# Transformer layer: MLA and sparse attention heads, then a gated SiLU FFN

A Trainium2 kernel in Tile, and a series of changes to it. Each change is traced through the code, then its result is given.

program() lists weight blocks and attention steps in one fixed order, and layer_kernel dispatches each step in turn. Stream loads a block into a wraw tile and, unless it is a w1k or w1v block, splits it into a rounded part whi on the scalar engine and a remainder wlo on the vector engine, with three slots for each; matmuls add three products of such parts. NSA head pairs go through scores, transposes and value products into an O tile, MLA heads follow, the output projections add into x, and a feed-forward block ends the layer. PSUM offers two slots for ds, two for PT and one each for S0, S1 and O. The framework derives every wait and slot hand-over from the order in which the code writes and reads the tiles.

## The inputs

The reference program's inputs, by name, type and shape:

~~~text
x: float32 [1, 256, 2048]
attn_norm_g: float32 [1, 2048]
w_in: float32 [1, 2048, 2672]
mla_q_norm_g: float32 [1, 512]
mla_kv_norm_g: float32 [1, 256]
w_uq: float32 [1, 512, 1536]
w_uk: float32 [1, 256, 1024]
w_uv: float32 [1, 256, 1024]
cmp_pos_k: float32 [1, 32, 64]
cmp_pos_v: float32 [1, 32, 64]
w_cmp_k1: float32 [1, 2048, 128]
w_cmp_k2: float32 [1, 128, 64]
w_cmp_v1: float32 [1, 2048, 128]
w_cmp_v2: float32 [1, 128, 64]
w_o: float32 [1, 2048, 2048]
ffn_norm_g: float32 [1, 2048]
w_gate: float32 [1, 2048, 5632]
w_up: float32 [1, 2048, 5632]
w_down: float32 [1, 5632, 2048]
final_norm_g: float32 [2048]
~~~

## The kernel

This version passes the check below. Parts that the changes do not touch are left out, as marked.

~~~python
from contextlib import ExitStack
import numpy as np
import concourse.bass as bass
import concourse.tile as tile
from concourse import mybir
from concourse._compat import with_exitstack
F32 = mybir.dt.float32
F32R = mybir.dt.float32r
BF16 = mybir.dt.bfloat16
AF = mybir.ActivationFunctionType
ALU = mybir.AluOpType
AX = mybir.AxisListType
P = 128
S = 256
D = 2048
KD = D // P
FF = 5632
NF = FF // P
NFH = NF // 2
EPS = 1e-6
NEG = -1e30
C_Q, C_KV, C_KR, C_NQ = 0, 512, 768, 832
C_KC, C_VC, C_KS, C_VS, C_KW, C_VW, C_G = 1856, 1984, 2112, 2240, 2368, 2496, 2624
G1W = 880
KSW = 544
MLA_SCALE = 192.0 ** -0.5
NSA_SCALE = 0.125
def program():
    s = [("w", ("g1", k)) for k in range(KD)]
    def w(*keys):
        return [("w", k) for k in keys]
    def A(name, i):
        return [(name, i, 0), (name, i, 1)]
    s += [("rb0",)] + w(("q", 0, 0)) + [("gates",)] + w(("q", 0, 1), ("w1k", 0), ("q", 1, 0))
    s += [("rope_k",)] + w(("w1k", 1), ("q", 1, 1), ("w1v", 0), ("cq", 0, 0))
    s += [("ck",)] + w(("w1v", 1), ("cq", 0, 1))
    extra = [A("cq", 1), A("cq", 2), A("cq", 3), A("ckv", 0), A("ckv", 1), [("uk", 0)],
             [("uk", 1), ("uv", 0), ("uv", 1)], [("uq", 0), ("uq", 1), ("uq", 2)],
             [("woN", 0, 0), ("uq", 3), ("woN", 0, 1)]]
    after = {(0, 3): [("cv",)], (3, 0): [("ssq", "q")], (3, 3): [("rb", "q")],
             (5, 0): [("ssq", "kv")], (5, 1): [("rb", "kv")], (8, 0): [("rope", 0)], (8, 1): [("rope", 1)]}
    late = []
    for p in range(9):
        d = (A("q", p + 2) if p + 2 < 8 else []) + extra[p]
        if p < 8:
            s += [("qk", p, 0)]
        s += late
        late = []
        for i, k in enumerate(d):
            s += w(k)
            if i == 0 and p > 0:
                s += [("t", p - 1, 0), ("tc", p - 1)]
            if i == 1:
                if p < 8:
                    s += [("qk", p, 1)]
                if p > 0:
                    s += [("t", p - 1, 1)]
            if i == 2 and p > 0:
                s += [("pv", p - 1, 0)]
                late = [("pv", p - 1, 1), ("pvc", p - 1)]
            if i == 3:
                s += late[:1]
                late = late[1:]
            s += after.get((p, i), [])
    s += [("mqk", 0)] + late
    extra = [[("woN", 0, 2), ("woN", 0, 3)]]
    for dg in range(1, 4):
        extra += [([("uq", 3 + dg)] if dg < 3 else []) + [("woN", dg, 0), ("woN", dg, 1)],
                  [("woN", dg, 2), ("woN", dg, 3)]]
    for m in range(1, 8):
        d = extra[m - 1]
        s += w(d[0]) + [("mqk", m), ("mt", m - 1)] + w(*d[1:]) + [("mpv", m - 1)]
    s += [("mt", 7)] + w(("woM", 0, 0)) + [("mpv", 7)] + w(("woM", 0, 1), ("woM", 0, 2), ("woM", 0, 3))
    for dg in range(1, 4):
        s += w(("woM", dg, 0), ("woM", dg, 1)) + [("tp", dg - 1)] + w(("woM", dg, 2), ("woM", dg, 3))
    for h in range(2):
        for f in range(h * NFH, (h + 1) * NFH):
            if f == 0:
                s += w(("gate", 0, 0), ("up", 0, 0)) + [("tp", 3)] + w(("gate", 1, 0), ("up", 1, 0))
# ... lines 80 to 84 left out
def plan():
    return [k[1] for k in program() if k[0] == "w"]
def width(key):
    return G1W if key[0] == "g1" else 1024
class Stream:
    DMA_AHEAD = 3
    SPLIT_AHEAD = 2
    def __init__(self, nc, pool, order, src):
        self.nc, self.pool, self.order, self.src = nc, pool, order, src
        self.raw, self.done = {}, {}
        self.nd = self.ns = self.nu = 0
        self.cuts = {0: (0, 368, G1W)}
        self.apart = {}
    def _dma(self, upto):
        while self.nd < min(upto, len(self.order)):
            i = self.nd
            w = width(self.order[i])
            t = self.pool.tile([P, 1024], F32, tag="wraw", name=f"wraw{i}", bufs=self.DMA_AHEAD)
            cut = self.cuts.get(i, (0, w))
            for c0, c1 in zip(cut, cut[1:]):
                self.nc.sync.dma_start(t[:, c0:c1], self.src(i)[:, c0:c1])
            self.raw[i] = t
            self.nd += 1
    def _split(self, upto):
        nc = self.nc
        while self.ns < min(upto, len(self.order)):
            i = self.ns
            self._dma(i + 1)
            raw = self.raw.pop(i)
            if self.order[i][0] in ("w1k", "w1v"):
                self.done[i] = raw
            else:
                w = width(self.order[i])
                if i in self.apart:
                    hi, lo = (self.apart[i].tile([P, 1024], F32R, name=f"w{n}{i}") for n in ("hi", "lo"))
                else:
                    hi, lo = (self.pool.tile([P, 1024], F32R, tag=f"w{n}", name=f"w{n}{i}", bufs=3)
                              for n in ("hi", "lo"))
                cut = self.cuts.get(i, (0, w))
                for c0, c1 in zip(cut, cut[1:]):
                    nc.scalar.copy(hi[:, c0:c1], raw[:, c0:c1])
                    nc.vector.tensor_sub(lo[:, c0:c1], raw[:, c0:c1], hi[:, c0:c1].bitcast(F32))
                self.done[i] = (hi, lo)
            self.ns += 1
    def get(self, key):
        i = self.nu
        assert self.order[i] == key, (self.order[i], key)
        self.nu += 1
        self._dma(i + self.DMA_AHEAD)
        self._split(i + self.SPLIT_AHEAD)
        return self.done.pop(i)
@with_exitstack
def layer_kernel(ctx: ExitStack, tc: tile.TileContext, a: dict, out: bass.AP):
# ... lines 138 to 140 left out
    def wsrc(i):
        return a["g1"][i] if i < i_w else a["w"][i - i_w]
    cp = ctx.enter_context(tc.tile_pool(name="consts", bufs=1))
    wp = ctx.enter_context(tc.tile_pool(name="weights", bufs=1))
    W = Stream(nc, wp, order, wsrc)
    gcols = cp.tile([P, 38], F32, name="gcols")
    identb = cp.tile([P, P], BF16, name="identb")
    maskb = cp.tile([P, 2, P], BF16, name="maskb")
    cst1 = cp.tile([P, 544], F32, name="cst1")
    ident, maskf, w2 = cst1[:, 0:128], cst1[:, 128:256], cst1[:, 256:384]
    VM = cst1[:, 384:448].rearrange("p (t h c) -> p t h c", t=2, h=2)
    VV = cst1[:, 448:512].rearrange("p (t h c) -> p t h c", t=2, h=2)
    posk, posv = cst1[:, 512:528], cst1[:, 528:544]
    cst2 = cp.tile([P, 640], F32, name="cst2")
    perm, cosT, sinT = cst2[:, 0:128], cst2[:, 128:384], cst2[:, 384:640]
    dummy = cp.tile([P, 2], F32, name="dummy")
    half = cp.tile([P, 2], F32, name="half")
    ones = cp.tile([P, 1], F32, name="ones")
    x = cp.tile([P, 2, D], F32, name="x")
    RB = cp.tile([P, S], F32, name="RB")
    RBq = cp.tile([P, S], F32, name="RBq")
    RBkv = cp.tile([P, S], F32, name="RBkv")
    rstd = cp.tile([P, 4, 2], F32, name="rstd")
    ssq = cp.tile([P, 2, 2, 4], F32, name="ssq")
    gates = cp.tile([P, 2, 48], F32, name="gates")
    oT = cp.tile([P, 16, 2, S], F32R, name="oT")
# ... lines 167 to 170 left out
    def rms_rstd(dst, ss, n):
        nc.vector.tensor_scalar(dst, ss, 1.0 / n, EPS, op0=ALU.mult, op1=ALU.add)
        nc.gpsimd.tensor_tensor(dst, dst, half, op=ALU.pow)
    def bcast_rows(dst, col, ps):
        for t in range(2):
            nc.tensor.transpose(ps[:, t * P:(t + 1) * P], col[:, t:t + 1].to_broadcast([P, P]), ident)
        nc.scalar.copy(dst, ps[:, 0:S])
    def mmA(ps, hi, lo, act, start, stop):
        nc.tensor.matmul(ps[0:hi.shape[1], :], hi, act, start=start, stop=False)
        nc.tensor.matmul(ps[0:hi.shape[1], 0:S], lo, act[:, 0, :], start=False, stop=stop)
    def mm3(ps, hi, lo, act, start, stop):
        nc.tensor.matmul(ps, hi, act[:, 0, :], start=start, stop=False)
        nc.tensor.matmul(ps, hi, act[:, 1, :], start=False, stop=False)
        nc.tensor.matmul(ps, lo, act[:, 0, :], start=False, stop=stop)
    ps = ctx.enter_context(tc.tile_pool(name="ps", bufs=1, space=bass.MemoryType.PSUM))
    def bank(tag, name):
        return ps.tile([P, 512], F32, tag=tag, name=name, bufs=2 if tag in ("ds", "PT") else 1)
    def bank2(name):
        return ps.tile([P, 2, 512], F32, tag="S1", name=name)
# ... lines 190 to 192 left out
    hp = ctx.enter_context(tc.tile_pool(name="hT", bufs=1))
    ap = att.enter_context(tc.tile_pool(name="att", bufs=1))
    def square_sum(t, i):
        sq = ap.tile([P, 512], F32, tag="scr", name="sq", bufs=3)
        nc.scalar.activation(sq, x[:, t, i * 512:(i + 1) * 512], AF.Square, accum_out=ssq[:, 0, t, i:i + 1])
    def evac(pt, rb, name, rows=P, tag="u"):
        u = ap.tile([P, S], F32, tag=tag, name=f"u_{name}", bufs=2 if tag == "u" else 1)
        nc.vector.tensor_mul(u[:rows], pt[:rows, 0:S], rb[:rows])
        return u
    def evac2(pt, rb, name):
        u = ap.tile([P, 2, S], F32, tag="scr", name=f"u_{name}", bufs=3)
        nc.vector.tensor_mul(u, pt.rearrange("p (a c) -> p a c", a=2), rb[:, None, :].to_broadcast([P, 2, S]))
        return u
    hT = hp.tile([P, KD, 2, S], F32R, tag="big", name="hT")
    KS = [ap.tile([P, KSW], F32R, name=f"KS{g}") for g in range(2)]
    KA = [ap.tile([P, KSW], F32R, name=f"KA{g}") for g in range(2)]
# ... lines 209 to 212 left out
    cols = [(0, 128), (128, 256), (256, 368), (368, 496), (496, 624)]
    def after(dst):
        nc.gpsimd.tensor_copy(dst, lo[:, 0:1].bitcast(F32))
    xcs = {}
    for k in range(KD):
        if k in (0, 1, 6, 10):
            c0 = (k + 3) // 4 * 4 if k < 6 else k + 2
            t = xcs[c0] = ap.tile([P, 4, S], F32, tag="xt", name=f"xt{c0}", bufs=2)
# ... lines 221 to 257 left out
        for t in range(2):
            h_, l_ = hT[:, k, 0, t * P:(t + 1) * P], hT[:, k, 1, t * P:(t + 1) * P]
            nc.tensor.matmul(ps_v[t][:, 0:S], h_, hi[:, 624:880], start=st, stop=False)
            nc.tensor.matmul(ps_v[t][:, 0:S], h_, lo[:, 624:880], start=False, stop=False)
            nc.tensor.matmul(ps_v[t][:, 0:S], l_, hi[:, 624:880], start=False, stop=sp)
    assert next(steps) == ("rb0",)
    bcast_rows(RB, rstd[:, 0, :], bank("O", "ps_rb"))
    kc = evac(ps_k[0], RB, "kc")
    vc = evac(ps_k[1], RB, "vc")
    krg = evac(ps_k[2], RB, "krg", rows=112, tag="krg")
    def blocks_of(src, pos, name):
        t = ap.tile([P, 768], F32, tag="e", name=f"bl_{name}", bufs=4)
        bl = t[:, 0:512].rearrange("p (j g c) -> p j g c", j=16, g=2)
        k2 = t[:, 512:768].rearrange("p (g m) -> p g m", g=2)
        nc.gpsimd.memset(t[:, 0:512], 0.0)
        for g in range(2):
            for l in range(2):
                nc.scalar.copy(k2[64 * l:64 * l + 64, g, :], src[64 * g:64 * g + 64, l:S:2])
        for g in range(2):
            for j in (0, 8):
                nc.gpsimd.tensor_tensor(bl[:, j:j + 8, g, 0:15],
                                        k2[:, g, j:j + 120].rearrange("p (c l) -> p l c", l=8),
                                        pos[:, j:j + 8, None].to_broadcast([P, 8, 15]), op=ALU.add)
        return bl
    def put_keys(u, off, name):
        khi = ap.tile([P, S], F32R, tag="kh", name=f"kh_{name}")
        nc.scalar.copy(khi, u)
        kv = [t.rearrange("p (a c) -> p a c", a=2)[:, :, off:off + P] for t in KS]
        ka = [t.rearrange("p (a c) -> p a c", a=2)[:, :, off:off + P] for t in KA]
        for g in range(2):
            r = slice(64 * g, 64 * g + 64)
            hv = khi[r].bitcast(F32).rearrange("p (a c) -> p a c", a=2)
            uv = u[r].rearrange("p (a c) -> p a c", a=2)
            nc.vector.tensor_copy(kv[g][0:64], hv)
            nc.scalar.copy(kv[g][64:128], hv)
            nc.vector.tensor_sub(ka[g][0:64], uv, hv)
    bl = {"k": blocks_of(kc, posk, "k"), "v": blocks_of(vc, posv, "v")}
    put_keys(evac(ps_k[3], RB, "ks"), 0, "ks")
    put_keys(evac(ps_k[4], RB, "kw"), P, "kw")
    VH = ap.tile([P, 2, 4, 2, 64], F32R, name="VH")
    VL = ap.tile([P, 2, 4, 2, 64], F32R, name="VL")
    for t in range(2):
        vf = ap.tile([P, S], F32, tag="u", name=f"vf{t}", bufs=2)
        nc.vector.tensor_scalar(vf, ps_v[t][:, 0:S], rstd[:, 0, t:t + 1], None, op0=ALU.mult)
        vf4 = vf.rearrange("p (b c) -> p b c", b=4)
        nc.scalar.copy(VH[:, t, :, 0, :], vf4)
        nc.scalar.copy(VH[:, t, :, 1, :], VH[:, t, :, 0, :].bitcast(F32))
        nc.vector.tensor_sub(VL[:, t, :, 0, :], vf4, VH[:, t, :, 0, :].bitcast(F32))
        nc.vector.tensor_copy(VL[:, t, :, 1, :], VL[:, t, :, 0, :].bitcast(F32))
    def do_gates():
        gp = bank("S0", "ps_g")
        for t in range(2):
            nc.tensor.transpose(gp[:, t * P:t * P + 112], krg[0:112, t * P:(t + 1) * P], ident[0:112, 0:112])
        nc.scalar.activation(gates, gp[:, 0:S].rearrange("p (t c) -> p t c", t=2)[:, :, 64:112], AF.Exp, scale=-1.0)
        nc.vector.tensor_scalar(gates, gates, 1.0, None, op0=ALU.add)
        nc.vector.reciprocal(gates, gates)
    VCS = [ap.tile([80, 2, 64], F32R, name=f"VCS{g}") for g in range(2)]
    PCT = [ap.tile([80, 512], F32R, name=f"PCT{i}") for i in range(2)]
# ... lines 316 to 318 left out
    def compress_hidden(which, j, w):
# ... lines 320 to 324 left out
        if j == 1:
            e = ap.tile([P, 32], F32, tag="he", name=f"he{which}")
            hs = ap.tile([P, 32], F32, tag="hs" + which, name=f"hs{which}")
            hid = st["h" + which][:, 0:32]
            nc.scalar.activation(e, hid, AF.Exp, scale=-1.0)
            nc.vector.tensor_scalar(e, e, 1.0, None, op0=ALU.add)
            nc.vector.reciprocal(e, e)
            nc.vector.tensor_mul(hs, hid, e)
            st["hs" + which] = hs
    def compress_keys():
        o = st["hk"][:, 256:512]
        nc.tensor.matmul(o[0:64, 0:32], w2[:, 0:64], st["hsk"], start=True, stop=True)
        for g in range(2):
            src = o[0:64, 16 * g:16 * g + 16]
            nc.scalar.copy(KS[g][0:64, 256:272], src)
            nc.scalar.copy(KS[g][64:128, 256:272], src)
            nc.vector.tensor_sub(KA[g][0:64, 256:272], src, KS[g][0:64, 256:272].bitcast(F32))
    def compress_values():
        o = st["hv"][:, 256:512]
        for g in range(2):
            nc.tensor.matmul(o[0:16, 64 * g:64 * g + 64], st["hsv"][:, 16 * g:16 * g + 16], w2[:, 64:128],
                             start=True, stop=True)
        for g in range(2):
            src = o[0:16, 64 * g:64 * g + 64]
            for r in (0, 64):
                for d in range(2):
                    nc.scalar.copy(VCS[g][r:r + 16, d, :], src)
            for d in range(2):
                nc.vector.tensor_sub(VCS[g][32:48, d, :], src, VCS[g][0:16, d, :].bitcast(F32))
    def nsa_q(p, pt):
        qs = ap.tile([P, 2, S], F32R, tag="qs", name=f"qs{p}", bufs=2)
        qa = ap.tile([P, 2, S], F32R, tag="qa", name=f"qa{p}", bufs=2)
        nc.gpsimd.dma_start(qa[64:70], a["augq"][:, 2 * p:2 * p + 2, :])
        u = evac(pt, RB, f"q{p}")
        nc.scalar.copy(qs[0:64, 0, :], u[0:64])
        nc.scalar.copy(qs[64:128, 1, :], u[64:128])
        nc.vector.tensor_sub(qs[64:128, 0, :], u[0:64], qs[0:64, 0, :].bitcast(F32))
        nc.vector.tensor_sub(qs[0:64, 1, :], u[64:128], qs[64:128, 1, :].bitcast(F32))
        nc.gpsimd.tensor_copy(qa[0:64, 0, :], qs[0:64, 0, :].bitcast(F32))
        nc.scalar.copy(qa[0:64, 1, :], qs[64:128, 1, :].bitcast(F32))
        st["q", p] = qs, qa
    def nsa_scores(p, hh):
        g, h = p // 4, 2 * p + hh
        qs, qa = st["q", p]
        if hh == 0:
            st["sc", p] = ap.tile([P, 2, 2, 16], F32, tag="sc", name=f"sc{p}", bufs=2)
        sc = st["sc", p]
        s0 = bank("S0", f"s0_{h}")
        s1 = bank2(f"s1_{h}")
        q0, q1 = slice(0, P), slice(P, S)
# ... lines 375 to 382 left out
        nm = ap.tile([P, 2, 2], F32, tag="nm", name=f"nm{h}", bufs=2)
        ls = ap.tile([P, 2, 2], F32, tag="ls", name=f"ls{h}", bufs=2)
# ... lines 385 to 387 left out
        nc.vector.tensor_reduce(nm[:, 1, :], v1, axis=AX.XY, op=ALU.max)
        nc.vector.tensor_scalar(nm, nm, -NSA_SCALE, None, op0=ALU.mult)
        nc.vector.tensor_add(sc[:, 0, hh, :], s0[:, 256:272], VM[:, 0, 0, :])
        nc.vector.tensor_add(sc[:, 1, hh, :], s1[:, 0, 256:272], VM[:, 1, 0, :])
        e = ap.tile([P, 768], F32, tag="e", name=f"e{h}", bufs=4)
        for r in range(2):
            nc.scalar.activation(e[:, r * P:(r + 1) * P], v0[:, r, :], AF.Exp, bias=nm[:, 0, r:r + 1],
                                 scale=NSA_SCALE, accum_out=ls[:, 0, r:r + 1])
        for r in range(2):
            ev = e[:, S + r * S:S + (r + 1) * S].rearrange("p (b k) -> p b k", b=2)
            nc.scalar.activation(ev, v1[:, r, :, :], AF.Exp, bias=nm[:, 1, r:r + 1],
                                 scale=NSA_SCALE, accum_out=ls[:, 1, r:r + 1])
        nc.vector.reciprocal(ls, ls)
        nc.vector.tensor_mul(ls, ls, gates[:, :, 3 * h + 1:3 * h + 3])
        for r in range(2):
            w = e[:, r * P:(r + 1) * P]
            nc.vector.tensor_scalar(w, w, ls[:, 0, r:r + 1], None, op0=ALU.mult)
            w = e[:, S + r * S:S + (r + 1) * S]
            nc.vector.tensor_scalar(w, w, ls[:, 1, r:r + 1], None, op0=ALU.mult)
        st["e", p, hh] = e
        if hh == 1:
            mc = ap.tile([P, 2, 2], F32, tag="mc", name=f"mc{p}", bufs=2)
            lc = ap.tile([P, 2, 2], F32, tag="lc", name=f"lc{p}", bufs=2)
            nc.vector.tensor_reduce(mc, sc, axis=AX.X, op=ALU.max)
            nc.gpsimd.tensor_tensor(sc, sc, mc[:, :, :, None].to_broadcast([P, 2, 2, 16]), op=ALU.subtract)
            nc.scalar.activation(sc, sc, AF.Exp, scale=NSA_SCALE)
            nc.vector.tensor_reduce(lc, sc, axis=AX.X, op=ALU.add)
            nc.vector.reciprocal(lc, lc)
            nc.vector.tensor_mul(lc, lc, gates[:, :, 6 * p:6 * p + 6:3])
            nc.gpsimd.tensor_tensor(sc, sc, VV, op=ALU.mult)
            nc.gpsimd.tensor_tensor(sc, sc, lc[:, :, :, None].to_broadcast([P, 2, 2, 16]), op=ALU.mult)
    def nsa_transpose(p, r):
        ph = ap.tile([P, 2, 384], F32R, tag="ph", name=f"ph{p}_{r}", bufs=2)
        pl = ap.tile([P, 2, 384], F32R, tag="pl", name=f"pl{p}_{r}", bufs=2)
        for hh in range(2):
            pt = bank("PT", f"pt{p}_{r}_{hh}")
            e = st["e", p, hh]
            for i, c in enumerate((r * P, S + r * S, S + r * S + P)):
                nc.tensor.transpose(pt[:, i * P:(i + 1) * P], e[:, c:c + P], ident)
            nc.scalar.copy(ph[:, hh, :], pt[:, 0:384])
            nc.vector.tensor_sub(pl[:, hh, :], pt[:, 0:384], ph[:, hh, :].bitcast(F32))
        st["pt", p, r] = ph, pl
    def nsa_pv(p, r):
        g = p // 4
        if r == 0:
            st["o"] = ps.tile([P, 2, S], F32, tag="O", name=f"o{p}")
# ... lines 434 to 439 left out
            oo = o if c == 0 else o[:, :, P:S]
            nc.tensor.matmul(oo, vh, ph[:, :, cs], start=r == 0 and c == 0, stop=False)
            nc.tensor.matmul(oo, vl, ph[:, :, cs], start=False, stop=False)
            nc.tensor.matmul(oo, vh, pl[:, :, cs], start=False, stop=False)
    def cmp_transpose(p):
        sc = st["sc", p]
        pc = bank("O", f"pc{p}")
        for hh in range(2):
            for t in range(2):
                nc.tensor.transpose(pc[0:16, hh * S + t * P:hh * S + (t + 1) * P], sc[:, t, hh, :], ident)
        q = PCT[p % 2]
        nc.scalar.copy(q[0:16, :], pc[0:16, :])
        nc.vector.tensor_copy(q[32:48, :], q[0:16, :].bitcast(F32))
        nc.vector.tensor_sub(q[64:80, :], pc[0:16, :], q[0:16, :].bitcast(F32))
    def cmp_pv(p):
        g, o = p // 4, st["o"]
        nc.tensor.matmul(o, VCS[g].rearrange("p a d -> p (a d)"), PCT[p % 2].rearrange("p (a c) -> p a c", a=2),
                         start=False, stop=True)
        for hh in range(2):
            rr = slice(64 * hh, 64 * hh + 64)
            nc.scalar.copy(oT[rr, 8 + p, 0, :], o[rr, hh, :])
            nc.vector.tensor_sub(oT[rr, 8 + p, 1, :], o[rr, hh, :], oT[rr, 8 + p, 0, :].bitcast(F32))
    cqT = ap.tile([P, 4, 2, S], F32R, name="cqT")
    ckvT = ap.tile([P, 2, 2, S], F32R, tag="xt", name="ckvT", bufs=2)
    sqs = ap.tile([P, 2, S], F32, tag="xt", name="sqs", bufs=2)
    KRH = ap.tile([P, S], F32R, name="KRH")
    KRL = ap.tile([P, S], F32R, name="KRL")
    QR = oT[:, 4:8]
    def split(dh, dl, u, eng=nc.vector):
        nc.scalar.copy(dh, u)
        eng.tensor_sub(dl, u, dh.bitcast(F32))
    def latent(pt, dst, i, gi, name):
        u = evac(pt, RB, name)
        g = gcols[:, gi:gi + 1]
        if i == 0:
            nc.scalar.activation(sqs[:, 0, :], u, AF.Square)
        else:
            nc.scalar.activation(sqs[:, 1, :], u, AF.Square)
            nc.vector.tensor_add(sqs[:, 0, :], sqs[:, 0, :], sqs[:, 1, :])
        nc.scalar.activation(dst[:, i, 0, :], u, AF.Copy, scale=g)
        nc.vector.scalar_tensor_tensor(dst[:, i, 1, :], u, g, dst[:, i, 0, :].bitcast(F32),
                                       op0=ALU.mult, op1=ALU.subtract)
    def latent_sum(name):
        which, n = (1, 512) if name == "q" else (2, 256)
        sp = bank("ds", f"ps_ss{name}")
        for t in range(2):
            nc.tensor.matmul(sp[:, t:t + 1], sqs[:, 0, t * P:(t + 1) * P], ones, start=True, stop=True)
        rms_rstd(rstd[:, which, :], sp[:, 0:2], n)
    def latent_rows(name):
        which, rb = (1, RBq) if name == "q" else (2, RBkv)
        bcast_rows(rb, rstd[:, which, :], bank("ds", f"ps_rb{name}"))
    def rope_key():
        rp = bank("S0", "ps_ropek")
        nc.tensor.matmul(rp[0:64, 0:S], perm[0:64, 0:64], krg[0:64], start=True, stop=True)
        t = ap.tile([P, S], F32, tag="u", name="rt_k", bufs=2)
        nc.vector.tensor_mul(t[0:64], rp[0:64, 0:S], sinT[0:64])
        nc.gpsimd.tensor_mul(krg[0:64], krg[0:64], cosT[0:64])
        nc.gpsimd.tensor_add(t[0:64], krg[0:64], t[0:64])
        split(KRH[0:64], KRL[0:64], t[0:64])
        nc.scalar.copy(KRH[64:128], KRH[0:64].bitcast(F32))
        nc.vector.tensor_copy(KRL[64:128], KRL[0:64].bitcast(F32))
    def rope_queries(j):
# ... lines 502 to 516 left out
    def mla_scores(m):
# ... lines 518 to 529 left out
        nm = ap.tile([P, 2, 2], F32, tag="nm", name=f"mnm{m}", bufs=2)
        ls = ap.tile([P, 2, 2], F32, tag="ls", name=f"mls{m}", bufs=2)
# ... lines 532 to 534 left out
        e = ap.tile([P, 768], F32, tag="e", name=f"me{m}", bufs=4)
# ... lines 536 to 542 left out
    def mla_transpose(m):
        e = st["me", m]
        pt = bank("PT", f"mpt{m}")
        for i in range(3):
            nc.tensor.transpose(pt[:, i * P:(i + 1) * P], e[:, i * P:(i + 1) * P], ident)
        ph = ap.tile([P, 2, 384], F32R, tag="ph", name=f"mph{m}", bufs=2)
        pl = ap.tile([P, 2, 384], F32R, tag="pl", name=f"mpl{m}", bufs=2)
        split(ph[:, 0, :], pl[:, 0, :], pt[:, 0:384])
        st["mp", m] = ph, pl
    def mla_pv(m):
        ph, pl = st["mp", m]
        o = ps.tile([P, 2, S], F32, tag="O", name=f"mo{m}")
        mc = slice(m * P, (m + 1) * P)
        for c in range(2):
            cs = slice(0, S) if c == 0 else slice(S, 384)
            oo = o[:, 0, :] if c == 0 else o[:, 0, P:S]
            nc.tensor.matmul(oo, VMM[:, c, 0, mc], ph[:, 0, cs], start=c == 0, stop=False)
            nc.tensor.matmul(oo, VMM[:, c, 1, mc], ph[:, 0, cs], start=False, stop=False)
            nc.tensor.matmul(oo, VMM[:, c, 0, mc], pl[:, 0, cs], start=False, stop=c == 1)
        split(oT[:, m, 0, :], oT[:, m, 1, :], o[:, 0, :])
# ... lines 563 to 591 left out
    def w_uk(j, w):
        hi, lo = w
        for i in range(2):
            m = 4 * j + 2 * i
            pt = bank("ds", f"ps_kn{m}")
            for b in range(2):
                for k in range(2):
                    c = slice((4 * i + 2 * b + k) * P, (4 * i + 2 * b + k + 1) * P)
                    mm3(pt[:, b * S:(b + 1) * S], hi[:, c], lo[:, c], ckvT[:, k], k == 0, k == 1)
            u = evac2(pt, RBkv, f"kn{m}")
            split(KN[:, m:m + 2, 0, :], KN[:, m:m + 2, 1, :], u, nc.gpsimd)
    def w_uv(j, w):
        hi, lo = w
        for t in range(2):
            pt = bank("ds", f"ps_mv{j}{t}")
            for k in range(2):
                h_, l_ = ckvT[:, k, 0, t * P:(t + 1) * P], ckvT[:, k, 1, t * P:(t + 1) * P]
                wh, wl = hi[:, k * 512:(k + 1) * 512], lo[:, k * 512:(k + 1) * 512]
                nc.tensor.matmul(pt, h_, wh, start=k == 0, stop=False)
                nc.tensor.matmul(pt, h_, wl, start=False, stop=False)
                nc.tensor.matmul(pt, l_, wh, start=False, stop=k == 1)
            vf = ap.tile([P, 512], F32, tag="scr", name=f"mvf{j}{t}", bufs=3)
            cs = slice(j * 512, (j + 1) * 512)
            nc.scalar.activation(vf, pt, AF.Copy, scale=rstd[:, 2, t:t + 1])
            split(VMM[:, t, 0, cs], VMM[:, t, 1, cs], vf, nc.gpsimd)
    def w_uq(j, w):
        hi, lo = w
        pt = bank("ds" if j < 3 else "S0" if j == 3 else "PT", f"ps_uq{j}")
        for b in range(2):
            for k in range(4):
                c = slice((4 * b + k) * P, (4 * b + k + 1) * P)
                mm3(pt[:, b * S:(b + 1) * S], hi[:, c], lo[:, c], cqT[:, k], k == 0, k == 3)
        u = evac2(pt, RBq, f"uq{j}")
        if j < 2:
            st["qr", j] = u
        else:
            for b in range(2):
                m = 2 * (j - 2) + b
                qn = ap.tile([P, 2, S], F32R, tag="qa" if b else "qs", name=f"qn{m}", bufs=2)
                split(qn[:, 0, :], qn[:, 1, :], u[:, b, :])
                st["qn", m] = qn
    def w_o(key, w):
        name, dg, j = key
        hi, lo = w
        c0 = 2 * j + (8 if name == "woN" else 0)
        if j == 0:
            if dg % 2 == 0:
                st["wo"] = [bank("ds", f"{name}{dg}_{t}") for t in range(2)]
            else:
                b = bank2(f"{name}{dg}")
                st["wo"] = [b[:, 0, :], b[:, 1, :]]
        pts = st["wo"]
        for k in range(2):
            wh, wl = hi[:, k * 512:(k + 1) * 512], lo[:, k * 512:(k + 1) * 512]
            for t in range(2):
                h_, l_ = oT[:, c0 + k, 0, t * P:(t + 1) * P], oT[:, c0 + k, 1, t * P:(t + 1) * P]
                first, last = j == 0 and k == 0, j == 3 and k == 1
                nc.tensor.matmul(pts[t], h_, wh, start=first, stop=False)
                nc.tensor.matmul(pts[t], h_, wl, start=False, stop=False)
                nc.tensor.matmul(pts[t], l_, wh, start=False, stop=last)
        if j == 3:
            for t in range(2):
                xs = x[:, t, dg * 512:(dg + 1) * 512]
                nc.vector.tensor_add(xs, xs, pts[t])
            if name == "woM":
                for t in range(2):
                    square_sum(t, dg)
    KN = VMM = h2T = None
    for step in steps:
        op, args = step[0], step[1:]
        if op == "w":
            key = args[0]
            n = key[0]
            if n == "gate":
                break
            if n == "uk" and KN is None:
                big = hp.tile([P, KD, 2, S], F32R, tag="big", name="kn_v")
                KN = big[:, 0:8]
                VMM = big[:, 8:16].rearrange("p (t s a) h c -> p t s (a h c)", t=2, s=2)
            if n == "woM" and h2T is None:
                h2T = hp.tile([P, KD, 2, S], F32R, tag="big", name="h2T")
            w = W.get(key)
            if n in ("q", "cq", "ckv"):
                w_in_block(key, w)
            elif n in ("w1k", "w1v"):
                compress_hidden(n[2], key[1], w)
            elif n in ("woN", "woM"):
                w_o(key, w)
            else:
                {"uk": w_uk, "uv": w_uv, "uq": w_uq}[n](key[1], w)
        else:
            {"gates": do_gates, "rope_k": rope_key, "ck": compress_keys, "cv": compress_values,
             "ssq": latent_sum, "rb": latent_rows, "rope": rope_queries, "qk": nsa_scores, "t": nsa_transpose,
             "pv": nsa_pv, "tc": cmp_transpose, "pvc": cmp_pv, "mqk": mla_scores, "mt": mla_transpose,
             "mpv": mla_pv, "tp": transpose_x}[op](*args)
    def gate_up(key, w):
        n, f, j = key
        hi, lo = w
        if j == 0:
            st[n, f] = bank("ds" if n == "gate" else "PT", f"{n}{f}")
        for kk in range(8):
            k, c = 8 * j + kk, slice(kk * P, (kk + 1) * P)
            mmA(st[n, f], hi[:, c], lo[:, c], h2T[:, k], k == 0, k == KD - 1)
    while step[0] == "w":
        gate_up(step[1], W.get(step[1]))
        step = next(steps)
    transpose_x(*step[1:])
    nc.vector.tensor_reduce(ssq[:, 1, :, 0], ssq[:, 0, :, :], axis=AX.X, op=ALU.add)
    rms_rstd(rstd[:, 3, :], ssq[:, 1, :, 0], D)
    att.close()
    fp = ctx.enter_context(tc.tile_pool(name="ffn", bufs=1))
    aT = fp.tile([P, NFH, 2, S], F32R, name="aT")
    gfin = fp.tile([P, D], F32, name="gfin")
    nc.gpsimd.dma_start(gfin, a["gfin"])
    W.apart = {len(order) - 2: fp, len(order) - 1: fp}
    def next_weights(*key):
        assert next(steps) == ("w", key)
        return W.get(key)
    def activate(h, f):
        t2 = fp.tile([P, 2, S], F32, tag="t2", name=f"t2_{h}_{f}", bufs=2)
        u = fp.tile([P, 2, S], F32, tag="gu", name=f"u_{h}_{f}", bufs=2)
        sl = fp.tile([P, S], F32, tag="sl", name=f"sl_{h}_{f}", bufs=2)
        for b, n in enumerate(("gate", "up")):
            pt = st[n, h * NFH + f]
            nc.scalar.copy(t2[:, b, :], pt[:, S:])
            nc.vector.tensor_add(t2[:, b, :], pt[:, 0:S], t2[:, b, :])
        nc.gpsimd.tensor_mul(u, t2, RB[:, None, :].to_broadcast([P, 2, S]))
        nc.scalar.activation(sl, u[:, 0, :], AF.Silu)
        nc.vector.tensor_mul(u[:, 1, :], sl, u[:, 1, :])
        split(aT[:, f, 0, :], aT[:, f, 1, :], u[:, 1, :])
    for h in range(2):
# ... lines 723 to 733 left out
        for dg in range(4):
# ... lines 735 to 741 left out
            def down(t, j, w):
                hi, lo = w
                for k in range(2):
                    f = 2 * j + k
                    wh, wl = hi[:, k * 512:(k + 1) * 512], lo[:, k * 512:(k + 1) * 512]
                    h_, l_ = aT[:, f, 0, t * P:(t + 1) * P], aT[:, f, 1, t * P:(t + 1) * P]
                    nc.tensor.matmul(pts[t], h_, wh, start=f == 0, stop=False)
                    nc.tensor.matmul(pts[t], h_, wl, start=False, stop=False)
                    nc.tensor.matmul(pts[t], l_, wh, start=False, stop=f == NFH - 1)
# ... lines 751 to 758 left out
            for t in range(2):
# ... lines 760 to 766 left out
                sq = fp.tile([P, 512], F32, tag="sq", name=f"fsq{dg}{t}", bufs=2)
# ... lines 768 to 775 left out
                for c0, c1 in ((0, 512), (512, 1024), (1024, 1536), (1536, 2048)):
# ... lines 777 to 783 left out
                    nc.sync.dma_start(out[0, t * P:(t + 1) * P, c0:c1], xv)
def _chunks(w, k0, k1, c0, c1):
    return w[k0 * P:k1 * P, c0:c1].reshape(k1 - k0, P, c1 - c0).transpose(1, 0, 2).reshape(P, -1)
def _pack(inp):
# ... lines 788 to 823 left out
def _round12(v):
    m, e = np.frexp(v.astype(np.float64))
    return np.ldexp(np.rint(m * 4096.0) / 4096.0, e)
def _constants():
# ... lines 828 to 835 left out
    inv = np.float32(10000.0) ** (-np.arange(0, 64, 2, dtype=np.float32) / np.float32(64))
    ang = t.astype(np.float32)[:, None] * inv[None, :]
    co, si = np.cos(ang).T.astype(np.float32), np.sin(ang).T.astype(np.float32)
    c["cosT"] = np.concatenate([co] * 4, 0)
    c["sinT"] = np.concatenate([-si, si] * 2, 0)
    ce = 16 * np.arange(16) + 31
    valid = (ce[None, :] <= t[:, None]) & (np.arange(16) < 15)[None, :]
    vm = np.where(valid, 0.0, NEG)
    vm[:, 15] = -3e38
    def tok(v):
        v = v.astype(np.float32).reshape(2, P, 1, 16).transpose(1, 0, 2, 3)
        return np.ascontiguousarray(np.broadcast_to(v, (P, 2, 2, 16)))
    c["VM"], c["VV"] = tok(vm), tok(valid)
    pos = np.zeros(KSW)
    pos[0:128] = pos[128:256] = np.arange(128)
    pos[256:272] = ce
    pos[272:400] = pos[400:528] = np.arange(128, 256)
    one = np.ones(KSW)
    c["augk"] = np.stack([pos, one, one, pos, one, one]).astype(np.float32)
# ... lines 855 to 859 left out
    for s_ in (sh, sl):
        st = -s_[:, None] * t[None, :]
        sth = _round12(st)
        rows += [np.broadcast_to(s_[:, None], (16, S)), sth, st - sth]
    c["augq"] = np.stack(rows).astype(np.float32)
    return c
def kernel(**inputs):
# ... lines 867 to 886 left out
    aps = {k: nc.dram_tensor(f"in_{k}_dram", v.shape, mybir.dt.from_np(v.dtype), kind="ExternalInput").ap()
           for k, v in arr.items()}
    out = nc.dram_tensor("out_0_dram", (1, S, D), mybir.dt.from_np(np.dtype("float32")), kind="ExternalOutput").ap()
# ... lines 890 to 894 left out
~~~

## The check

Each version is built for the chip and then run in the instruction-level simulator with its race detector on. The run must end, and the outputs must be finite and agree with the reference within bounds. A version can fail by a data race (a PSUM bank conflict among them), a semaphore race, a deadlock, NaN or inf, wrong values, a read of memory that it has not written, or a refusal by the build. The simulator fills memory that was never written with NaN and refuses most reads of bytes that still belong to an earlier tile. Tile gives a tile its slot at its first write; tiles of one tag take their slots in the order in which the code first writes them, while other ready work may be reordered; a deadlock over slots is found when the kernel is built.

## Change 1, to the kernel above

~~~diff
--- before.py
+++ after.py
@@ -37,39 +37,33 @@
     extra = [A("cq", 1), A("cq", 2), A("cq", 3), A("ckv", 0), A("ckv", 1), [("uk", 0)],
              [("uk", 1), ("uv", 0), ("uv", 1)], [("uq", 0), ("uq", 1), ("uq", 2)],
              [("woN", 0, 0), ("uq", 3), ("woN", 0, 1)]]
-    after = {(0, 3): [("cv",)], (3, 0): [("ssq", "q")], (3, 3): [("rb", "q")],
-             (5, 0): [("ssq", "kv")], (5, 1): [("rb", "kv")], (8, 0): [("rope", 0)], (8, 1): [("rope", 1)]}
-    late = []
+    after = {(0, 3): [("cv",)], (3, 0): [("ssq", "q")], (3, 2): [("rb", "q")],
+             (5, 0): [("ssq", "kv")], (5, 1): [("rb", "kv")], (8, 0): [("rope", 0), ("rope", 1)]}
     for p in range(9):
         d = (A("q", p + 2) if p + 2 < 8 else []) + extra[p]
         if p < 8:
             s += [("qk", p, 0)]
-        s += late
-        late = []
+        if p > 1:
+            s += [("pvc", p - 2)]
         for i, k in enumerate(d):
-            s += w(k)
+            s += w(k) + after.get((p, i), [])
             if i == 0 and p > 0:
-                s += [("t", p - 1, 0), ("tc", p - 1)]
+                s += [("t", p - 1, 0)]
             if i == 1:
                 if p < 8:
                     s += [("qk", p, 1)]
                 if p > 0:
-                    s += [("t", p - 1, 1)]
+                    s += [("pv", p - 1, 0), ("t", p - 1, 1), ("tc", p - 1)]
             if i == 2 and p > 0:
-                s += [("pv", p - 1, 0)]
-                late = [("pv", p - 1, 1), ("pvc", p - 1)]
-            if i == 3:
-                s += late[:1]
-                late = late[1:]
-            s += after.get((p, i), [])
-    s += [("mqk", 0)] + late
+                s += [("pv", p - 1, 1)]
+    s += [("mqk", 0), ("pvc", 7)]
     extra = [[("woN", 0, 2), ("woN", 0, 3)]]
     for dg in range(1, 4):
         extra += [([("uq", 3 + dg)] if dg < 3 else []) + [("woN", dg, 0), ("woN", dg, 1)],
                   [("woN", dg, 2), ("woN", dg, 3)]]
     for m in range(1, 8):
         d = extra[m - 1]
-        s += w(d[0]) + [("mqk", m), ("mt", m - 1)] + w(*d[1:]) + [("mpv", m - 1)]
+        s += [("mqk", m)] + w(d[0]) + [("mt", m - 1)] + w(*d[1:]) + [("mpv", m - 1)]
     s += [("mt", 7)] + w(("woM", 0, 0)) + [("mpv", 7)] + w(("woM", 0, 1), ("woM", 0, 2), ("woM", 0, 3))
     for dg in range(1, 4):
         s += w(("woM", dg, 0), ("woM", dg, 1)) + [("tp", dg - 1)] + w(("woM", dg, 2), ("woM", dg, 3))
@@ -95,6 +89,7 @@
         self.nd = self.ns = self.nu = 0
         self.cuts = {0: (0, 368, G1W)}
         self.apart = {}
+        self.share = 0
     def _dma(self, upto):
         while self.nd < min(upto, len(self.order)):
             i = self.nd
@@ -123,7 +118,10 @@
                 cut = self.cuts.get(i, (0, w))
                 for c0, c1 in zip(cut, cut[1:]):
                     nc.scalar.copy(hi[:, c0:c1], raw[:, c0:c1])
-                    nc.vector.tensor_sub(lo[:, c0:c1], raw[:, c0:c1], hi[:, c0:c1].bitcast(F32))
+                    c2 = c1 - self.share
+                    nc.vector.tensor_sub(lo[:, c0:c2], raw[:, c0:c2], hi[:, c0:c2].bitcast(F32))
+                    if c2 < c1:
+                        nc.gpsimd.tensor_sub(lo[:, c2:c1], raw[:, c2:c1], hi[:, c2:c1].bitcast(F32))
                 self.done[i] = (hi, lo)
             self.ns += 1
     def get(self, key):
@@ -280,7 +278,7 @@
                                         pos[:, j:j + 8, None].to_broadcast([P, 8, 15]), op=ALU.add)
         return bl
     def put_keys(u, off, name):
-        khi = ap.tile([P, S], F32R, tag="kh", name=f"kh_{name}")
+        khi = ap.tile([P, S], F32R, tag="scr", name=f"kh_{name}", bufs=3)
         nc.scalar.copy(khi, u)
         kv = [t.rearrange("p (a c) -> p a c", a=2)[:, :, off:off + P] for t in KS]
         ka = [t.rearrange("p (a c) -> p a c", a=2)[:, :, off:off + P] for t in KA]
@@ -344,7 +342,6 @@
         for g in range(2):
             nc.tensor.matmul(o[0:16, 64 * g:64 * g + 64], st["hsv"][:, 16 * g:16 * g + 16], w2[:, 64:128],
                              start=True, stop=True)
-        for g in range(2):
             src = o[0:16, 64 * g:64 * g + 64]
             for r in (0, 64):
                 for d in range(2):
@@ -443,7 +440,7 @@
             nc.tensor.matmul(oo, vh, pl[:, :, cs], start=False, stop=False)
     def cmp_transpose(p):
         sc = st["sc", p]
-        pc = bank("O", f"pc{p}")
+        pc = bank("ds" if p < 7 else "S0", f"pc{p}")
         for hh in range(2):
             for t in range(2):
                 nc.tensor.transpose(pc[0:16, hh * S + t * P:hh * S + (t + 1) * P], sc[:, t, hh, :], ident)
@@ -616,7 +613,7 @@
             split(VMM[:, t, 0, cs], VMM[:, t, 1, cs], vf, nc.gpsimd)
     def w_uq(j, w):
         hi, lo = w
-        pt = bank("ds" if j < 3 else "S0" if j == 3 else "PT", f"ps_uq{j}")
+        pt = bank("ds" if j < 3 else "PT", f"ps_uq{j}")
         for b in range(2):
             for k in range(4):
                 c = slice((4 * b + k) * P, (4 * b + k + 1) * P)
~~~

The change reorders the attention steps in program(), moves cmp_transpose's pc to the ds and S0 banks and w_uq's fourth tile to PT, puts khi under scr, merges compress_values' loops and adds a share split to Stream. Two things are to be checked: whether every ds, S0, PT and O tile gets its slot in the new order, and whether pvc(7) precedes the woN step reading its oT columns.

`bank` gives ds and PT two slots and S0 one; O has one. In rounds 1 to 7 pc uses ds only inside its own tc: two lines read it into `PCT[p % 2]`, whose former reader pvc(p - 2) is a round older. In round 8 `("woN", 0, 0)` fills both ds slots until the adds at `j == 3`, in m == 1. By then pc7 sits in S0, and ps_uq3 in PT among transposes that are read within their own steps. pvc(p - 2) opens round p, so o{p-2} leaves O before pv(p - 1, 0) at `i == 1` needs it.

pvc(7) stands right after mqk(0) and writes oT column 8 + 7 = 15. Block j of woN reads columns 8 + 2j and 9 + 2j, so `("woN", 0, 3)`, in m == 1, is the first to read it.

Two khi tiles fit three scr slots, and share 0 makes c2 equal c1. In compress_values the second `start=True` clears written-bits and leaves the data, as the Trainium skill's page "PSUM — Partial Sum Buffer" states.

Verdict: it passes the check.

Result: the version passed the check.

## Change 2, on top of change 1

This one passes the check and is taken as given; some later changes start from it.

~~~diff
--- before.py
+++ after.py
@@ -89,7 +89,6 @@
         self.nd = self.ns = self.nu = 0
         self.cuts = {0: (0, 368, G1W)}
         self.apart = {}
-        self.share = 0
     def _dma(self, upto):
         while self.nd < min(upto, len(self.order)):
             i = self.nd
@@ -118,10 +117,7 @@
                 cut = self.cuts.get(i, (0, w))
                 for c0, c1 in zip(cut, cut[1:]):
                     nc.scalar.copy(hi[:, c0:c1], raw[:, c0:c1])
-                    c2 = c1 - self.share
-                    nc.vector.tensor_sub(lo[:, c0:c2], raw[:, c0:c2], hi[:, c0:c2].bitcast(F32))
-                    if c2 < c1:
-                        nc.gpsimd.tensor_sub(lo[:, c2:c1], raw[:, c2:c1], hi[:, c2:c1].bitcast(F32))
+                    nc.vector.tensor_sub(lo[:, c0:c1], raw[:, c0:c1], hi[:, c0:c1].bitcast(F32))
                 self.done[i] = (hi, lo)
             self.ns += 1
     def get(self, key):
@@ -278,7 +274,7 @@
                                         pos[:, j:j + 8, None].to_broadcast([P, 8, 15]), op=ALU.add)
         return bl
     def put_keys(u, off, name):
-        khi = ap.tile([P, S], F32R, tag="scr", name=f"kh_{name}", bufs=3)
+        khi = ap.tile([P, S], F32R, tag="kh", name=f"kh_{name}")
         nc.scalar.copy(khi, u)
         kv = [t.rearrange("p (a c) -> p a c", a=2)[:, :, off:off + P] for t in KS]
         ka = [t.rearrange("p (a c) -> p a c", a=2)[:, :, off:off + P] for t in KA]
~~~

## Change 3, on top of change 2

~~~diff
--- before.py
+++ after.py
@@ -53,18 +53,20 @@
                 if p < 8:
                     s += [("qk", p, 1)]
                 if p > 0:
-                    s += [("pv", p - 1, 0), ("t", p - 1, 1), ("tc", p - 1)]
+                    s += [("tc", p - 1)]
             if i == 2 and p > 0:
-                s += [("pv", p - 1, 1)]
-    s += [("mqk", 0), ("pvc", 7)]
+                s += [("pv", p - 1, 0), ("t", p - 1, 1)]
+                late = [("pv", p - 1, 1), ("pvc", p - 1)]
+            s += after.get((p, i), [])
+    s += [("mqk", 0)]
     extra = [[("woN", 0, 2), ("woN", 0, 3)]]
     for dg in range(1, 4):
         extra += [([("uq", 3 + dg)] if dg < 3 else []) + [("woN", dg, 0), ("woN", dg, 1)],
                   [("woN", dg, 2), ("woN", dg, 3)]]
     for m in range(1, 8):
         d = extra[m - 1]
-        s += [("mqk", m)] + w(d[0]) + [("mt", m - 1)] + w(*d[1:]) + [("mpv", m - 1)]
-    s += [("mt", 7)] + w(("woM", 0, 0)) + [("mpv", 7)] + w(("woM", 0, 1), ("woM", 0, 2), ("woM", 0, 3))
+        s += w(d[0]) + (late if m == 1 else []) + [("mqk", m), ("mt", m - 1)] + w(*d[1:]) + [("mpv", m - 1)]
+    s += w(("woM", 0, 0)) + [("mt", 7)] + w(("woM", 0, 1)) + [("mpv", 7)] + w(("woM", 0, 2), ("woM", 0, 3))
     for dg in range(1, 4):
         s += w(("woM", dg, 0), ("woM", dg, 1)) + [("tp", dg - 1)] + w(("woM", dg, 2), ("woM", dg, 3))
     for h in range(2):
~~~

The change moves pv(p - 1, 0) and t(p - 1, 1) to i == 2, puts pv(p - 1, 1) and pvc(p - 1) into late, which is emitted at m == 1, appends the after steps at the end of each iteration, and reorders the MLA steps. Two things are to be checked: whether the steps in after run as often as their buffers allow, and whether pv(p, 1) is issued before pvc(p) for every p.

`s += w(k) + after.get((p, i), [])` is kept from the version it starts from, and a second `s += after.get((p, i), [])` closes the iteration, so each of these steps is listed twice. compress_values rereads hsv, latent_sum rereads sqs and latent_rows rereads rstd, all unchanged in between, and the ds tiles of the last two are read within the step. The rope steps are doubled too; the outcome is decided without them.

`s += [("pvc", p - 2)]` still opens every round from 2 on. pv(p - 1, 1) now exists only in `late`, which rounds 1 to 8 overwrite at `i == 2` and which is emitted once, by `(late if m == 1 else [])`. It then holds pair 7. The steps pv(0, 1) to pv(6, 1) never enter the list.

r selects a gated branch: ls is multiplied by `gates[:, :, 3 * h + 1:3 * h + 3]`, and t(p, 1) transposes the r == 1 part of e. For pairs 0 to 6, cmp_pv closes o without that branch. Fourteen of sixteen heads, oT columns 8 to 14, reach woN incomplete.

Verdict: it gives wrong values.

Result: the version gave wrong values.

~~~text
output 0 (1, 256, 2048): relative error 1.101e+00 (under 2e-2 is asked for); farthest at (0, 103, 121): 55.23408889770508 for -136.13836669921875
~~~

## Change 4, to the kernel above

~~~diff
--- before.py
+++ after.py
@@ -657,6 +657,7 @@
                 for t in range(2):
                     square_sum(t, dg)
     KN = VMM = h2T = None
+    W.share = 256
     for step in steps:
         op, args = step[0], step[1:]
         if op == "w":
@@ -692,6 +693,7 @@
         for kk in range(8):
             k, c = 8 * j + kk, slice(kk * P, (kk + 1) * P)
             mmA(st[n, f], hi[:, c], lo[:, c], h2T[:, k], k == 0, k == KD - 1)
+    W.share = 0
     while step[0] == "w":
         gate_up(step[1], W.get(step[1]))
         step = next(steps)
@@ -845,7 +847,7 @@
     def tok(v):
         v = v.astype(np.float32).reshape(2, P, 1, 16).transpose(1, 0, 2, 3)
         return np.ascontiguousarray(np.broadcast_to(v, (P, 2, 2, 16)))
-    c["VM"], c["VV"] = tok(vm), tok(valid)
+    c["VM"], c["VV"] = tok(vm), tok(np.broadcast_to(valid.any(1)[:, None], (S, 16)))
     pos = np.zeros(KSW)
     pos[0:128] = pos[128:256] = np.arange(128)
     pos[256:272] = ce
~~~

The change sets W.share to 256 before the step loop and to 0 before the gate and up blocks, and builds VV from whether a row has any valid compressed block. Two things are to be checked: whether Stream._split still writes all of lo correctly under these settings, and whether the entries of sc that VM masks contribute zero in every row once VV is applied.

Stream in this kernel has no line that reads `share`. _split issues `nc.scalar.copy(hi[:, c0:c1], raw[:, c0:c1])` and one vector subtraction into `lo[:, c0:c1]` for every cut, and the cuts of a block together cover 0 to 880 or 0 to 1024. Setting the attribute to 256 and back to 0 changes no instruction, so lo is written in full.

VM adds 0 to valid blocks, -1e30 to masked ones and -3e38 to column 15. The first block ends at position 31, so rows 31 to 255 have a valid block. There mc is a real score, the masked differences times 0.125 lie near -1.25e29 and -3.75e37, and the Exp gives zero. lc sums valid terms only, and multiplying a zero by 1 in place of 0 leaves it zero.

In rows 0 to 30 every score is absorbed into -1e30. mc is -1e30, fifteen entries become exp(0) = 1, and column 15, still finite in fp32, becomes 0. lc is 15, its reciprocal is finite, and `valid.any(1)` is false, so VV clears the row as the block mask did.

Verdict: it passes the check.

Result: the version passed the check.

## Change 5, on top of change 2

~~~diff
--- before.py
+++ after.py
@@ -436,7 +436,7 @@
             nc.tensor.matmul(oo, vh, pl[:, :, cs], start=False, stop=False)
     def cmp_transpose(p):
         sc = st["sc", p]
-        pc = bank("ds" if p < 7 else "S0", f"pc{p}")
+        pc = bank("ds", f"pc{p}")
         for hh in range(2):
             for t in range(2):
                 nc.tensor.transpose(pc[0:16, hh * S + t * P:hh * S + (t + 1) * P], sc[:, t, hh, :], ident)
~~~

The change makes cmp_transpose take its PSUM tile pc from the ds tag for every pair, where pair 7 took it from S0. Two things are to be checked: whether a ds slot can be had by pc7 alongside the w_o tiles of woN 0, and whether PCT[1] holds pair 7's values before cmp_pv(7) reads it.

The ds tag has two slots, filled in the order of first writes. In round 8 `("woN", 0, 0)` comes at i == 0: `st["wo"] = [bank("ds", f"{name}{dg}_{t}") for t in range(2)]` makes two tiles, and the matmuls of that step write both. They are read only by `nc.vector.tensor_add(xs, xs, pts[t])` under `j == 3`, that is in `("woN", 0, 3)` of m == 1. tc(7) comes between, at i == 1 of round 8, and its pc7 asks for a third ds tile. Two of two slots are taken, so pc7 waits.

PCT[1] receives pair 7 from pc7 in cmp_transpose(7). cmp_pv(7) reads PCT[1] and then writes oT column 8 + 7 = 15. `("woN", 0, 3)` has c0 = 14 and reads columns 14 and 15.

The circle is closed: pc7 waits for a ds slot, the slots wait for the adds of `("woN", 0, 3)`, its matmuls wait for column 15, that waits for cmp_pv(7), and cmp_pv(7) waits for pc7. The weights of the stalled woN blocks stay unread, so the three-slot weight tags fill up behind them.

Verdict: it deadlocks.

Result: the version deadlocked.

~~~text
DeadlockException: Deadlock detected!
Tile whi60_3167 (needed by I-3169, InstTensorCopy from kernel.py::119) is waiting for a slot of tag 'whi' of pool 'weights' (bufs=3); all of that tag's slots are held by whi57_2996, whi58_3064, whi59_3141.
Tile pc7_3054 (needed by I-3055, InstMatmult from kernel.py::442) is waiting for a slot of tag 'ds' of pool 'ps' (bufs=2); all of that tag's slots are held by woN0_0_2949, woN0_1_2950.
Tile wraw63_3265 (needed by I-3266, InstDMACopy from kernel.py::99) is waiting for a slot of tag 'wraw' of pool 'weights' (bufs=3); all of that tag's slots are held by wraw60_3139, wraw61_3165, wraw62_3218.
If the tiles on a line above must be live at the same time, raise bufs= for their tag or give some of them another tag.
  line 883, in kernel: with _tile.TileContext(nc, schedule_with_timeline_sim=True) as tc:
~~~

## Change 6, on top of change 2

~~~diff
--- before.py
+++ after.py
@@ -468,7 +468,7 @@
             nc.scalar.activation(sqs[:, 0, :], u, AF.Square)
         else:
             nc.scalar.activation(sqs[:, 1, :], u, AF.Square)
-            nc.vector.tensor_add(sqs[:, 0, :], sqs[:, 0, :], sqs[:, 1, :])
+            nc.gpsimd.tensor_add(sqs[:, 0, :], sqs[:, 0, :], sqs[:, 1, :])
         nc.scalar.activation(dst[:, i, 0, :], u, AF.Copy, scale=g)
         nc.vector.scalar_tensor_tensor(dst[:, i, 1, :], u, g, dst[:, i, 0, :].bitcast(F32),
                                        op0=ALU.mult, op1=ALU.subtract)
@@ -609,7 +609,7 @@
             split(VMM[:, t, 0, cs], VMM[:, t, 1, cs], vf, nc.gpsimd)
     def w_uq(j, w):
         hi, lo = w
-        pt = bank("ds" if j < 3 else "PT", f"ps_uq{j}")
+        pt = bank("ds" if j < 3 else "S0" if j == 3 else "PT", f"ps_uq{j}")
         for b in range(2):
             for k in range(4):
                 c = slice((4 * b + k) * P, (4 * b + k + 1) * P)
~~~

The change moves latent's accumulating add on sqs from the vector engine to GpSimd, and has w_uq take its tile for j == 3 from S0 instead of PT. Two things are to be checked: whether sqs[:, 0, :] holds the complete sum when latent_sum reads it, and whether ps_uq3 gets and releases the S0 slot in order with the other S0 tiles around it.

In latent the scalar engine writes `sqs[:, 0, :]` for i == 0 and `sqs[:, 1, :]` otherwise, and GpSimd now adds the two. All three operands are in SBUF, which GpSimd can reach; the Trainium skill's "GPSIMD Engine Reference" denies it PSUM, not SBUF. The framework makes the add wait for the Square, the next Square into `sqs[:, 1, :]` wait for the add, and latent_sum's matmuls wait for the last add. The cq blocks end in round 2 and `("ssq", "q")` follows in round 3; the ckv blocks end in round 4 and `("ssq", "kv")` follows in round 5. Each sum is complete when read.

S0 has one slot. s0_15 belongs to qk(7, 1) in round 7. In round 8 ps_uq3 comes at i == 1, and tc(7), with pc7, stands after it in the same iteration. evac2 reads ps_uq3 into a scr tile; three scr slots serve, since the tiles of uq0 and uq1 can hold two at most and that of uq2 is read in its own step. Nothing in w_uq(3) needs pc7, so ps_uq3 takes the slot after s0_15 and passes it on to pc7.

Verdict: it passes the check.

Result: the version passed the check.

## Change 7, on top of change 2

~~~diff
--- before.py
+++ after.py
@@ -650,6 +650,7 @@
                 for t in range(2):
                     square_sum(t, dg)
     KN = VMM = h2T = None
+    W.share = 256
     for step in steps:
         op, args = step[0], step[1:]
         if op == "w":
@@ -685,6 +686,7 @@
         for kk in range(8):
             k, c = 8 * j + kk, slice(kk * P, (kk + 1) * P)
             mmA(st[n, f], hi[:, c], lo[:, c], h2T[:, k], k == 0, k == KD - 1)
+    W.share = 0
     while step[0] == "w":
         gate_up(step[1], W.get(step[1]))
         step = next(steps)
@@ -838,7 +840,7 @@
     def tok(v):
         v = v.astype(np.float32).reshape(2, P, 1, 16).transpose(1, 0, 2, 3)
         return np.ascontiguousarray(np.broadcast_to(v, (P, 2, 2, 16)))
-    c["VM"], c["VV"] = tok(vm), tok(valid)
+    c["VM"], c["VV"] = tok(vm), tok(np.broadcast_to(valid.any(1)[:, None], (S, 16)))
     pos = np.zeros(KSW)
     pos[0:128] = pos[128:256] = np.arange(128)
     pos[256:272] = ce
~~~

The change assigns W.share 256 ahead of the step loop and 0 ahead of the gate and up blocks, and replaces the per-block VV mask by a per-row one that is set where any block is valid. Two things are to be checked: whether masked entries of sc are zero after the Exp in every row that VV keeps, and whether the splitting in Stream stays correct under both share values.

sc receives VM: 0 for a valid block, -1e30 for a masked one, -3e38 in column 15. `ce` starts at 31, so `valid.any(1)` is true for rows 31 to 255 and VV keeps them whole. In those rows mc is the largest real score. A masked entry minus mc, times `NSA_SCALE` = 0.125, is about -1.25e29, and column 15 about -3.75e37; the Exp of either is zero in fp32. The sum lc has valid terms only, and the kept masked entries stay zero through both multiplications.

Rows 0 to 30 have no valid block. There the scores vanish against -1e30, fifteen entries become 1, column 15 becomes 0, and lc is 15. Its reciprocal is finite and VV is 0 over the row, so it contributes nothing.

For the stream, the version it starts from has no `share` in Stream. _split issues one `nc.vector.tensor_sub(lo[:, c0:c1], raw[:, c0:c1], hi[:, c0:c1].bitcast(F32))` per cut, whatever value the attribute holds. Under 256 and under 0 the same instructions cover all columns of lo.

Verdict: it passes the check.

Result: the version passed the check.
